# Timing of the state-space chunk pipeline and its first loads against the paired-product stream

A Trainium2 kernel in Tile, reviewed for correctness before it was run.

## The reference

~~~python
import math
import jax, jax.numpy as jnp
from jax import lax
import numpy as np
D_MODEL = 1024
BATCH = 1
SEQ = 1024
DEPTH = 1
ATT_HEADS = 16
ATT_KV_HEADS = 2
ATT_HEAD_DIM = 64
ATT_WIDTH = ATT_HEADS * ATT_HEAD_DIM
KV_WIDTH = ATT_KV_HEADS * ATT_HEAD_DIM
WINDOW = 128
ATT_BLOCK = 128
REL_BUCKETS = 32
REL_MAX_DIST = 128
SG_GROUPS = 8
SG_CHUNK = 128
SG_WIDTH = 1024
SG_GROUP_DIM = SG_WIDTH // SG_GROUPS
SSM_WIDTH = 2 * D_MODEL
SSM_HEAD_DIM = 64
SSM_HEADS = SSM_WIDTH // SSM_HEAD_DIM
SSM_GROUPS = 4
SSM_STATE = 128
SSM_CONV = 4
SSM_CHUNK = 128
SSM_CONV_DIM = SSM_WIDTH + 2 * SSM_GROUPS * SSM_STATE
N_BRANCHES = 3
IN_SIZES = (ATT_WIDTH, KV_WIDTH, KV_WIDTH, ATT_WIDTH,
            SG_WIDTH, SG_WIDTH, SG_WIDTH,
            SSM_WIDTH, SSM_CONV_DIM, SSM_HEADS,
            N_BRANCHES * D_MODEL)
IN_COLS = sum(IN_SIZES)
EPS = 1e-6
kernel_name = "hybrid_swa_sgu_ssd_gated_merge"
def _split_points():
    return [int(v) for v in np.cumsum(np.array(IN_SIZES))[:-1]]
def rms_norm(x, g):
    xf = x.astype(jnp.float32)
    y = xf * lax.rsqrt(jnp.mean(xf * xf, axis=-1, keepdims=True) + EPS)
    return (y * g.astype(jnp.float32)).astype(x.dtype)
def t5_causal_bucket(dist):
    max_exact = REL_BUCKETS // 2
    dist_f = jnp.maximum(dist, 1).astype(jnp.float32)
    large = max_exact + (jnp.log(dist_f / max_exact) / math.log(REL_MAX_DIST / max_exact)
                         * (REL_BUCKETS - max_exact)).astype(jnp.int32)
    large = jnp.minimum(large, REL_BUCKETS - 1)
    return jnp.where(dist < max_exact, dist, large)
def sliding_window_attention(q, k, v, sinks, rel_bias):
    bsz, seq = q.shape[:2]
    nb = seq // ATT_BLOCK
    grp = ATT_HEADS // ATT_KV_HEADS
    qb = q.reshape(bsz, nb, ATT_BLOCK, ATT_KV_HEADS, grp, ATT_HEAD_DIM) * (ATT_HEAD_DIM ** -0.5)
    def band(t):
        tb = t.reshape(bsz, nb, ATT_BLOCK, ATT_KV_HEADS, ATT_HEAD_DIM)
        prev = jnp.pad(tb, ((0, 0), (1, 0), (0, 0), (0, 0), (0, 0)))[:, :-1]
        return jnp.concatenate([prev, tb], axis=2)
    kk, vv = band(k), band(v)
    logits = jnp.einsum('bnqkgd,bnskd->bnkgqs', qb, kk).astype(jnp.float32)
    qi = jnp.arange(ATT_BLOCK, dtype=jnp.int32)[:, None]
    kj = jnp.arange(2 * ATT_BLOCK, dtype=jnp.int32)[None, :]
    dist = qi + ATT_BLOCK - kj
    in_window = (dist >= 0) & (dist < WINDOW)
    key_exists = (jnp.arange(nb)[:, None] > 0) | (kj >= ATT_BLOCK)
    mask = in_window[None] & key_exists[:, None, :]
    bias = rel_bias.astype(jnp.float32)[t5_causal_bucket(jnp.maximum(dist, 0))]
    bias = jnp.transpose(bias, (2, 0, 1)).reshape(ATT_KV_HEADS, grp, ATT_BLOCK, 2 * ATT_BLOCK)
    logits = jnp.where(mask[None, :, None, None], logits + bias[None, None], -jnp.inf)
    sink = sinks.astype(jnp.float32).reshape(ATT_KV_HEADS, grp)[None, None, :, :, None, None]
    m = jnp.maximum(jnp.max(logits, axis=-1, keepdims=True), sink)
    p = jnp.exp(logits - m)
    p = p / (jnp.sum(p, axis=-1, keepdims=True) + jnp.exp(sink - m))
    out = jnp.einsum('bnkgqs,bnskd->bnqkgd', p.astype(vv.dtype), vv)
    return out.reshape(bsz, seq, ATT_WIDTH)
def chunked_spatial_gate(u, v, ln_g, ln_b, w_s, b_s):
    bsz, seq = u.shape[:2]
    nc = seq // SG_CHUNK
    vf = v.astype(jnp.float32)
    mu = jnp.mean(vf, axis=-1, keepdims=True)
    var = jnp.mean(jnp.square(vf - mu), axis=-1, keepdims=True)
    vn = ((vf - mu) * lax.rsqrt(var + EPS) * ln_g.astype(jnp.float32) + ln_b.astype(jnp.float32)).astype(v.dtype)
    vc = vn.reshape(bsz, nc, SG_CHUNK, SG_GROUPS, SG_GROUP_DIM)
    causal = jnp.tril(jnp.ones((SG_CHUNK, SG_CHUNK), dtype=bool))
    w = jnp.where(causal[None], w_s, jnp.zeros_like(w_s))
    mixed = jnp.einsum('gts,bcsgd->bctgd', w, vc) + jnp.transpose(b_s)[None, None, :, :, None]
    return u * mixed.reshape(bsz, seq, SG_WIDTH)
def causal_depthwise_conv(x, w, b):
    ch = x.shape[-1]
    y = lax.conv_general_dilated(x, w[:, None, :].astype(x.dtype), window_strides=(1,),
                                 padding=[(SSM_CONV - 1, 0)],
                                 dimension_numbers=('NWC', 'WIO', 'NWC'),
                                 feature_group_count=ch)
    return y + b
def ssd_mixer(z, xbc, dt_raw, conv_w, conv_b, dt_bias, a_log, d_skip, norm_g):
    bsz, seq = z.shape[:2]
    nc = seq // SSM_CHUNK
    hpg = SSM_HEADS // SSM_GROUPS
    L = SSM_CHUNK
    xbc = jax.nn.silu(causal_depthwise_conv(xbc, conv_w, conv_b))
    gn = SSM_GROUPS * SSM_STATE
    xs = xbc[..., :SSM_WIDTH]
    b_in = xbc[..., SSM_WIDTH:SSM_WIDTH + gn]
    c_in = xbc[..., SSM_WIDTH + gn:]
    dt = jax.nn.softplus(dt_raw.astype(jnp.float32) + dt_bias.astype(jnp.float32))
    a = -jnp.exp(a_log.astype(jnp.float32))
    x_heads = xs.astype(jnp.float32).reshape(bsz, seq, SSM_HEADS, SSM_HEAD_DIM)
    xdt = (x_heads * dt[..., None]).reshape(bsz, nc, L, SSM_GROUPS, hpg, SSM_HEAD_DIM)
    bc = b_in.astype(jnp.float32).reshape(bsz, nc, L, SSM_GROUPS, SSM_STATE)
    cc = c_in.astype(jnp.float32).reshape(bsz, nc, L, SSM_GROUPS, SSM_STATE)
    a_dt = (dt * a).reshape(bsz, nc, L, SSM_GROUPS, hpg).transpose(0, 3, 4, 1, 2)
    a_cs = jnp.cumsum(a_dt, axis=-1)
    causal = jnp.tril(jnp.ones((L, L), dtype=bool))
    seg = a_cs[..., :, None] - a_cs[..., None, :]
    decay_in = jnp.exp(jnp.where(causal, seg, -jnp.inf))
    cb = jnp.einsum('bclgn,bcsgn->bcgls', cc, bc)
    y_diag = jnp.einsum('bcgls,bgjcls,bcsgjp->bclgjp', cb, decay_in, xdt)
    decay_to_end = jnp.exp(a_cs[..., -1:] - a_cs)
    states = jnp.einsum('bcsgn,bgjcs,bcsgjp->bcgjpn', bc, decay_to_end, xdt)
    chunk_decay = jnp.exp(a_cs[..., -1])
    def carry_state(h, inp):
        dec, st = inp
        return h * dec[..., None, None] + st, h
    init = jnp.zeros((bsz, SSM_GROUPS, hpg, SSM_HEAD_DIM, SSM_STATE), jnp.float32)
    _, prev = lax.scan(carry_state, init, (jnp.moveaxis(chunk_decay, -1, 0), jnp.moveaxis(states, 1, 0)))
    prev = jnp.moveaxis(prev, 0, 1)
    y_off = jnp.einsum('bclgn,bcgjpn,bgjcl->bclgjp', cc, prev, jnp.exp(a_cs))
    y = (y_diag + y_off).reshape(bsz, seq, SSM_HEADS, SSM_HEAD_DIM) + d_skip.astype(jnp.float32)[:, None] * x_heads
    y = y.reshape(bsz, seq, SSM_WIDTH) * jax.nn.silu(z.astype(jnp.float32))
    yg = y.reshape(bsz, seq, SSM_GROUPS, SSM_WIDTH // SSM_GROUPS)
    yg = yg * lax.rsqrt(jnp.mean(yg * yg, axis=-1, keepdims=True) + EPS)
    y = yg.reshape(bsz, seq, SSM_WIDTH) * norm_g.astype(jnp.float32)
    return y.astype(z.dtype)
def hybrid_layer(x, w_in, g_pre, g_post, rel_bias, sinks, sg_ln_g, sg_ln_b, sg_w, sg_b,
                 conv_w, conv_b, dt_bias, a_log, d_skip, ssm_norm_g,
                 w_br_att, w_br_sg, w_br_ssm, w_out):
    bsz, seq = x.shape[:2]
    h = rms_norm(x, g_pre)
    proj = jnp.einsum('bsd,dc->bsc', h, w_in)
    (q, k, v, z_a, u, v_s, z_s, z_m, xbc, dt_raw, gate_logits) = jnp.split(proj, _split_points(), axis=-1)
    q = q.reshape(bsz, seq, ATT_HEADS, ATT_HEAD_DIM)
    k = k.reshape(bsz, seq, ATT_KV_HEADS, ATT_HEAD_DIM)
    v = v.reshape(bsz, seq, ATT_KV_HEADS, ATT_HEAD_DIM)
    y_att = sliding_window_attention(q, k, v, sinks, rel_bias) * jax.nn.silu(z_a)
    y_sg = chunked_spatial_gate(u, v_s, sg_ln_g, sg_ln_b, sg_w, sg_b) * jax.nn.silu(z_s)
    y_ssm = ssd_mixer(z_m, xbc, dt_raw, conv_w, conv_b, dt_bias, a_log, d_skip, ssm_norm_g)
    gates = jax.nn.sigmoid(gate_logits.reshape(bsz, seq, N_BRANCHES, D_MODEL))
    merged = (gates[:, :, 0] * (y_att @ w_br_att)
              + gates[:, :, 1] * (y_sg @ w_br_sg)
              + gates[:, :, 2] * (y_ssm @ w_br_ssm))
    out = merged @ w_out
    return x + rms_norm(out, g_post)
def setup_inputs(seed: int = 0) -> dict:
    key = jax.random.key(seed)
    ks = jax.random.split(key, 24)
    f32 = jnp.float32
    nrm = lambda k, shape, s: (jax.random.normal(k, shape, f32) * s)
    dt0 = jnp.exp(jax.random.uniform(ks[12], (DEPTH, SSM_HEADS), f32, math.log(1e-3), math.log(1e-1)))
    return {
        "x": nrm(ks[0], (BATCH, SEQ, D_MODEL), 1.0),
        "w_in": nrm(ks[1], (DEPTH, D_MODEL, IN_COLS), D_MODEL ** -0.5),
        "norm_pre": 1.0 + nrm(ks[2], (DEPTH, D_MODEL), 0.02),
        "norm_post": 1.0 + nrm(ks[3], (DEPTH, D_MODEL), 0.02),
        "rel_bias": nrm(ks[4], (REL_BUCKETS, ATT_HEADS), 0.5),
        "att_sinks": nrm(ks[5], (DEPTH, ATT_HEADS), 0.5),
        "sg_ln_g": 1.0 + nrm(ks[6], (DEPTH, SG_WIDTH), 0.02),
        "sg_ln_b": nrm(ks[7], (DEPTH, SG_WIDTH), 0.02),
        "sg_w": nrm(ks[8], (DEPTH, SG_GROUPS, SG_CHUNK, SG_CHUNK), SG_CHUNK ** -0.5),
        "sg_b": 1.0 + nrm(ks[9], (DEPTH, SG_GROUPS, SG_CHUNK), 0.02),
        "ssm_conv_w": nrm(ks[10], (DEPTH, SSM_CONV, SSM_CONV_DIM), SSM_CONV ** -0.5),
        "ssm_conv_b": nrm(ks[11], (DEPTH, SSM_CONV_DIM), 0.02),
        "ssm_dt_bias": dt0 + jnp.log(-jnp.expm1(-dt0)),
        "ssm_a_log": jnp.log(jax.random.uniform(ks[13], (DEPTH, SSM_HEADS), f32, 1.0, 16.0)),
        "ssm_d": 1.0 + nrm(ks[14], (DEPTH, SSM_HEADS), 0.02),
        "ssm_norm_g": 1.0 + nrm(ks[15], (DEPTH, SSM_WIDTH), 0.02),
        "w_br_att": nrm(ks[16], (DEPTH, ATT_WIDTH, D_MODEL), ATT_WIDTH ** -0.5),
        "w_br_sg": nrm(ks[17], (DEPTH, SG_WIDTH, D_MODEL), SG_WIDTH ** -0.5),
        "w_br_ssm": nrm(ks[18], (DEPTH, SSM_WIDTH, D_MODEL), SSM_WIDTH ** -0.5),
        "w_out": nrm(ks[19], (DEPTH, D_MODEL, D_MODEL), D_MODEL ** -0.5),
    }
def reference(x, w_in, norm_pre, norm_post, rel_bias, att_sinks, sg_ln_g, sg_ln_b, sg_w, sg_b,
              ssm_conv_w, ssm_conv_b, ssm_dt_bias, ssm_a_log, ssm_d, ssm_norm_g,
              w_br_att, w_br_sg, w_br_ssm, w_out):
    for layer in range(DEPTH):
        x = hybrid_layer(x, w_in[layer], norm_pre[layer], norm_post[layer], rel_bias,
                         att_sinks[layer], sg_ln_g[layer], sg_ln_b[layer], sg_w[layer], sg_b[layer],
                         ssm_conv_w[layer], ssm_conv_b[layer], ssm_dt_bias[layer], ssm_a_log[layer],
                         ssm_d[layer], ssm_norm_g[layer],
                         w_br_att[layer], w_br_sg[layer], w_br_ssm[layer], w_out[layer])
    return x
_first_inputs = setup_inputs
def setup_inputs(seed=0):
    import zlib
    import numpy as np
    out = dict(_first_inputs(seed))
    spreads = {}
    factors = {}
    for name, (base, spread) in spreads.items():
        noise = np.random.default_rng([zlib.crc32(name.encode()), seed]).standard_normal(out[name].shape)
        drawn = base * np.exp(spread * noise) if base else spread * noise
        out[name] = __import__('jax').numpy.asarray(drawn.astype(out[name].dtype))
    for name, factor in factors.items():
        out[name] = (out[name] * factor).astype(out[name].dtype)
    return out
_narrow_inputs = setup_inputs
def setup_inputs(seed=0):
    out = dict(_narrow_inputs(seed))
    wider = {'norm_post': 4.78,
     'att_sinks': 12.0,
     'sg_ln_g': 12.0,
     'sg_ln_b': 12.0,
     'sg_b': 9.56,
     'ssm_conv_b': 4.03,
     'ssm_d': 9.44,
     'ssm_norm_g': 5.35}
    for name, times in wider.items():
        mean = out[name].mean()
        out[name] = (mean + times * (out[name] - mean)).astype(out[name].dtype)
    return out
_drawn_inputs = setup_inputs
def setup_inputs(seed=0):
    import zlib
    import numpy as np
    out = dict(_drawn_inputs(seed))
    spreads = {}
    factors = {'att_sinks': 9.983, 'rel_bias': 3.633}
    for name, (base, spread) in spreads.items():
        noise = np.random.default_rng([zlib.crc32(name.encode()), seed]).standard_normal(out[name].shape)
        drawn = base * np.exp(spread * noise) if base else spread * noise
        out[name] = __import__('jax').numpy.asarray(drawn.astype(out[name].dtype))
    for name, factor in factors.items():
        out[name] = (out[name] * factor).astype(out[name].dtype)
    return out
~~~

## The kernel before

This version produced NaN or inf:

~~~text
NonfiniteError: x_dr_94 has 16384 nan elements, 25%
~~~

Parts that the change does not touch are left out, as marked.

~~~python
import math
from contextlib import ExitStack
import numpy as np
import concourse.bass as bass
import concourse.tile as tile
from concourse import mybir
from concourse.masks import make_identity
from concourse._compat import with_exitstack
F32 = mybir.dt.float32
F32R = mybir.dt.float32r
AF = mybir.ActivationFunctionType
ALU = mybir.AluOpType
AX = mybir.AxisListType
PSUM = bass.MemoryType.PSUM
DRAM = bass.MemoryType.DRAM
P = 128
S = 1024
D = 1024
NB = S // P
KT = D // P
EPS = 1e-6
NEG = -1e30
NGATE = 2
NPY = 2
OFF = {}
# ... lines 26 to 32 left out
def hybrid_kernel(ctx, tc, t, out):
    nc = tc.nc
    V, A, G, T = nc.vector, nc.scalar, nc.gpsimd, nc.tensor
    ctx.enter_context(tc.manual_schedule(engines={mybir.EngineType.PE}))
    const = ctx.enter_context(tc.tile_pool(name="const", bufs=1))
    dram = ctx.enter_context(tc.tile_pool(name="dram", bufs=1, space=DRAM))
    wp = ctx.enter_context(tc.tile_pool(name="wp", bufs=1))
    ps_mm = ctx.enter_context(tc.tile_pool(name="ps_mm", bufs=3, space=PSUM))
    ps_tr = ctx.enter_context(tc.tile_pool(name="ps_tr", bufs=2, space=PSUM))
    ac_open = ExitStack()
    ps_ac = ac_open.enter_context(tc.tile_pool(name="ps_ac", bufs=3, space=PSUM))
    def psum(pool, tag):
        return pool.tile([P, 512], F32, name="ps_" + tag, tag=tag)
    ident = const.tile([P, P], F32, name="ident")
    make_identity(nc, ident)
    mhalf_row = const.tile([P, 64], F32, name="mhalf_row")
# ... lines 49 to 53 left out
    bst = const.tile([P, NB, 4, 8], F32, name="bst")
    ssum = const.tile([P, 32], F32, name="ssum")
    acs, etot, dth, edec = (const.tile([P, NB, 32], F32, name=nm) for nm in ("acs", "etot", "dth", "edec"))
    y_dr = dram.tile([32, P, S], F32, name="y_dr")
    gate_dr = dram.tile([24, P, S], F32, name="gate_dr")
    acs_dr = dram.tile([2 * P, P], F32, name="acs_dr")
    v_dr = dram.tile([P, NB, P], F32, name="v_dr")
    vs_dr = dram.tile([P, NB, D], F32, name="vs_dr")
    rs_dr = dram.tile([32, P], F32, name="rs_dr")
    x_dr, z_dr = (dram.tile([4, NB, P, 4, P], F32, name=nm) for nm in ("x_dr", "z_dr"))
    bc_dr = dram.tile([4, NB, P, 2, P], F32, name="bc_dr")
    uz_dr = dram.tile([8, P, S], F32, name="uz_dr")
# ... lines 66 to 70 left out
    def load_w(src, pool=wp, bufs=3, eng=V):
        n = src.shape[-1]
        raw = pool.tile([P, n], F32, name="raw", tag="raw", bufs=bufs)
        nc.sync.dma_start(out=raw, in_=src)
        hi = pool.tile([P, n], F32R, name="whi", tag="whi", bufs=bufs)
        lo = pool.tile([P, n], F32R, name="wlo", tag="wlo", bufs=bufs)
# ... lines 77 to 97 left out
    def tc_unit(srcs, lhs, evac, n, mid=None, lead=False):
        def run(ws):
# ... lines 100 to 104 left out
            for tt, k0, k1 in plan:
# ... lines 106 to 108 left out
                for kt in range(k0, k1):
                    if mid is not None and kt == KT // 2:
                        mid(tt)
                    whi, wlo = ws[kt // per]
# ... lines 113 to 120 left out
    class Stream:
# ... lines 122 to 128 left out
        def _step(self):
            while True:
                if self.cur is None:
# ... lines 132 to 135 left out
                    self.cur, self.loaded = self.loaded, None
                if self.loaded is None and self.units:
                    self.loaded = self._load()
                c = next(self.cur, None)
# ... lines 140 to 155 left out
    class PairStream:
        AHEAD = 4
        def __init__(self, pool, lhs):
            self.pool, self.lhs = pool, lhs
            self.units, self.raw, self.b, self.ops, self.slot = [], {}, {}, {}, None
            self.prepared = self.done = 0
            self.late = None
            self.waiting, self.active, self.begun = [], [], []
        def add(self, *units):
            self.units.extend(units)
        def _load(self, u, k):
            if u < len(self.units) and (u, k) not in self.raw:
                r = wp.tile([P, 1024], F32, name="raw", tag="raw", bufs=3)
# ... lines 169 to 172 left out
        def _sum(self, u, out, x, y, op):
# ... lines 174 to 178 left out
            else:
                b[out] = self.pool.tile([P, 512], F32, name="ts", bufs=2)
# ... lines 181 to 186 left out
        def _prepare(self, q):
# ... lines 188 to 204 left out
            if q % 2 == 0:
                self.slot = [wp.tile([P, 1024], F32R, name=n, tag=n, bufs=3) for n in ("whi", "wlo")]
# ... lines 207 to 212 left out
        def _work(self):
            for _ in range(2 if len(self.waiting) > 3 else 1):
                while self.waiting and len(self.active) < 2 and (len(self.begun) < 2 or self.begun[-2] not in self.active):
                    self.active.append(self.waiting.pop(0))
                    self.begun.append(self.active[-1])
# ... lines 218 to 220 left out
        def _step(self):
            n = 7 * len(self.units)
            if self.done >= n:
                return None
            while self.prepared < min(n, self.done + 1 + self.AHEAD):
                self._prepare(self.prepared)
                self.prepared += 1
            if self.prepared == self.done + 1:
                self._second()
            u, i = divmod(self.done, 7)
            hi, lo = self.ops.pop(self.done)
            o = psum(ps_ax, "ax") if self.done % 4 == 3 else psum(ps_mm, "mm")
            self.done += 1
            if i == 0:
                self.t = {}
# ... lines 236 to 242 left out
            def tmp(name):
                t[name] = self.pool.tile([P, 516], F32, name="tp", bufs=8)
                return t[name][:, 4:]
            def block(b, eng, name, x, op=ALU.add):
                d = t[name][:, 4:]
                if x is o:
                    eng.tensor_tensor(d, d, o, op=op)
                else:
                    eng.tensor_tensor(d, x, d, op=op)
                self.units[u][1](b, t[name])
            if i == 0:
                A.copy(tmp("s1"), o)
            elif i == 1:
                t["u2"] = self.pool.tile([P, 512], F32, name="tu", bufs=1)
# ... lines 257 to 265 left out
            elif i == 5:
                block(21, V, "u3", o, ALU.subtract)
            else:
                block(11, V, "s1", o)
            self._work()
# ... lines 271 to 275 left out
    edge = ph1.enter_context(tc.tile_pool(name="edge", bufs=1, side="right"))
    wcv = edge.tile([P, 120], F32, name="wcv")[:, 0:96].rearrange("p (t k) -> p t k", k=4)
    hp = ph1.enter_context(tc.tile_pool(name="hp", bufs=1, side="right"))
    hB = {(i, j): [hp.tile([P, 4, 512], F32R, name=f"h{i}{j}{part}") for part in range(2)]
# ... lines 280 to 284 left out
    vsp = tc.tile_pool(name="vsp", bufs=1)
    vsp_open = ExitStack()
    vsp = vsp_open.enter_context(vsp)
    def gate_unit(i):
        def evac(half, ps):
            for f in range(2):
                gt = vsp.tile([P, 256], F32, name="vst", bufs=3)
# ... lines 292 to 295 left out
    def vs_unit(qd):
        def evac(tt, o):
            vt = vsp.tile([P, 256], F32, name="vst", bufs=3)
# ... lines 299 to 305 left out
    if True:
        with tc.tile_pool(name="xp", bufs=1) as xp:
            gpre = xp.tile([P, D], F32, name="gpre")
            dtr = xp.tile([P, NB, 32], F32, name="dtr")
            dtb = xp.tile([P, 32], F32, name="dtb")
            alog = xp.tile([P, 32], F32, name="alog")
            def load_x(tt):
                xt = xp.tile([P, D], F32, name="xt", bufs=2)
                for i in range(1 if tt else 2):
                    f = slice(i * 512, (i + 1) * 512) if tt == 0 else slice(0, D)
                    nc.sync.dma_start(out=xt[:, f], in_=t["x"][tt * P:(tt + 1) * P, f])
                return xt
            def norm(tt, xt):
                sq = xp.tile([P, D], mybir.dt.bfloat16, name="sq", bufs=1)
                ss = xp.tile([P, 2], F32, name="ss", bufs=2)
# ... lines 321 to 323 left out
                rs = xp.tile([P, 1], F32, name="rs", bufs=2)
                V.tensor_tensor(rs, ss[:, 0:1], ss[:, 1:2], op=ALU.add)
                rsqrt(rs, rs, 1.0 / D)
                hh = xp.tile([P, D], F32, name="hh", bufs=3)
# ... lines 328 to 345 left out
            def first_w(i):
                wfirst.append(load_w(t["w_first"][i], xp, 4, G if i % 2 else V))
            with tc.manual_schedule(engines={mybir.EngineType.DVE, mybir.EngineType.Activation}):
                hh[0] = norm(0, xts.pop(0))
# ... lines 350 to 361 left out
            def first_evac(tt, o):
                vt = xp.tile([P, 384], F32, name="vt", bufs=3)
# ... lines 364 to 381 left out
            ones = xp.tile([P, P], F32, name="ones")
            V.memset(ones, 1.0)
            tri = xp.tile([P, P], F32, name="tri")
# ... lines 385 to 387 left out
            lowr = xp.tile([P, P], F32, name="lowr")
# ... lines 389 to 392 left out
            ab = xp.tile([P, n], F32, name="ab")
            V.scalar_tensor_tensor(ab, dtf, -1.0, dtf, op0=ALU.mult, op1=ALU.max)
            e = xp.tile([P, n], F32, name="e")
# ... lines 396 to 399 left out
            s2 = xp.tile([P, n], F32, name="s2")
# ... lines 401 to 408 left out
            aneg = xp.tile([P, 32], F32, name="aneg")
            A.activation(aneg, alog, AF.Exp)
            adt = xp.tile([P, NB, 32], F32, name="adt")
# ... lines 412 to 425 left out
            for i in range(2):
                ps = psum(ps_tr, "tr")
                T.transpose(ps[:, :P], flat(acs)[:, i * P:(i + 1) * P], ident)
                at = xp.tile([P, P], F32, name="at", bufs=2)
                A.copy(at, ps[:, :P])
                nc.sync.dma_start(out=acs_dr[i * P:(i + 1) * P, :], in_=at)
    with ExitStack() as es:
        ac = es.enter_context(tc.tile_pool(name="ac", bufs=1, reuse_waits="tile"))
        kk = [[ac.tile([P, S], F32R, name=f"k{i}{j}") for j in range(2)] for i in range(2)]
# ... lines 435 to 445 left out
        def q_unit(pr):
            def evac(half, ps):
                if half == 0:
                    qs[pr] = [ac.tile([P, S], F32R, name=f"q{i}", bufs=2) for i in range(2)]
# ... lines 450 to 458 left out
        def za_unit(pr):
            def evac(half, ps):
                if half == 0:
                    za[pr] = ac.tile([P, S], F32, name="za", bufs=2)
# ... lines 463 to 467 left out
        bias = ac.tile([P, 16, P], F32, name="bias")
        nc.sync.dma_start(out=bias, in_=t["rel"])
        sink = ac.tile([P, 128], F32, name="sink")[:, 0:16]
        bcast_load(sink, t["sinks"])
        own = ac.tile([P, 2, P], F32, name="own")
# ... lines 473 to 475 left out
        va = ac.tile([P, NB, P], F32, name="va", tag="yst", bufs=2)
        nc.sync.dma_start(out=va, in_=v_dr)
        vhl = [ac.tile([P, NB, P], F32R, name=f"v{i}") for i in range(2)]
# ... lines 479 to 484 left out
        def att_scores(n):
            pr, b0 = n // 4, (n % 4) * 2
            khi, klo = kk[pr // 4]
            s = ac.tile([P, 2, 2, P + 1], F32, name="s", bufs=3)
# ... lines 489 to 491 left out
            for i in range(2):
                pl = psum(ps_ac, "ac").rearrange("p (b k) -> p b k", b=2)
                for bb in range(2):
                    b = b0 + bb
                    k0 = max(b - 1, 0) * P
                    o = pl[:, bb, P:] if b == 0 else pl[:, bb, :]
                    lq = qs[pr][i][:, b * P:(b + 1) * P]
                    T.matmul(o, lhsT=lq, rhs=khi[:, k0:(b + 1) * P], start=True, stop=False)
                    T.matmul(o, lhsT=lq, rhs=klo[:, k0:(b + 1) * P], start=False, stop=True)
                if b0 == 0:
                    G.memset(s[:, 0, i, 0:P], NEG)
                    A.copy(s[:, 1, i, 0:P], pl[:, 1, 0:P])
                else:
                    A.copy(s[:, :, i, 0:P], pl[:, :, 0:P])
                V.copy_predicated(s[:, :, i, 0:P], own.bitcast(mybir.dt.uint32), pl[:, :, P:])
# ... lines 507 to 509 left out
            mx = ac.tile([P, 4], F32, name="mx", bufs=3)
            V.tensor_reduce(mx, s4, axis=AX.X, op=ALU.max, negate=True)
            p = ac.tile([P, 4, P + 1], F32, name="p", bufs=3)
            den = ac.tile([P, 4], F32, name="den", bufs=3)
# ... lines 514 to 518 left out
        def att_transpose(n):
# ... lines 520 to 524 left out
            full = [ac.tile([P, 4, P], F32R, name=f"pt{i}", bufs=2) for i in range(2)]
# ... lines 526 to 528 left out
            for i in range(2):
                cur = ac.tile([P, 4, P], F32R, name=f"pc{i}", bufs=1)
                prv = ac.tile([P, 4, P], F32R, name=f"pp{i}", bufs=1)
# ... lines 532 to 538 left out
        def att_values(n):
# ... lines 540 to 552 left out
            lo = ac.tile([64, 512], F32, name="lo", bufs=1)
            A.copy(lo, po[64:P, :])
            if n % 4 == 0:
                yst[pr] = ac.tile([P, S], F32, name="yst", bufs=2)
# ... lines 557 to 564 left out
        for n in range(32 + 3):
            if n < 32:
                att_scores(n)
                if n % 4 == 0:
                    if n // 4 + 1 < 8:
                        st.add(q_unit(n // 4 + 1), za_unit(n // 4 + 1))
                    else:
                        st.add(*[vs_unit(qd) for qd in range(2, 4)], *[gate_unit(i) for i in range(NGATE)])
            st.fill(2.6)
# ... lines 574 to 581 left out
    sop = es7.enter_context(tc.tile_pool(name="sop", bufs=1, side="right", reuse_waits="tile"))
    s2, s1, s4 = ([sop.tile([P, 4, 512], F32R, name=f"S{i}{part}") for part in range(2)] for i in (2, 1, 4))
# ... lines 584 to 588 left out
    with tc.tile_pool(name="bp", bufs=1, reuse_waits="tile") as bp:
        made = []
        for kt in range(5):
            if kt < 4:
                r = {}
                for ij, h in hB.items():
                    r[ij] = bp.tile([P, 512], F32, name="r%d%d" % ij)
                    V.tensor_tensor(r[ij], h[0][:, kt, :].bitcast(F32), h[1][:, kt, :].bitcast(F32), op=ALU.add)
                x1, x2, x4 = (bp.tile([P, 512], F32, name=f"x{i}", bufs=2) for i in (1, 2, 4))
                x3 = bp.tile([P, 512], F32, name="x3", bufs=4)
# ... lines 599 to 612 left out
    ep = es7.enter_context(tc.tile_pool(name="ep", bufs=1, side="right", reuse_waits="tile"))
    ap_open = ExitStack()
    ap = ap_open.enter_context(tc.tile_pool(name="ap", bufs=1, side="right", reuse_waits="tile"))
    ac_open.close()
    ps_ac = ctx.enter_context(tc.tile_pool(name="ps_a2", bufs=2, space=PSUM))
    ps_ax = ctx.enter_context(tc.tile_pool(name="ps_ax", bufs=1, space=PSUM))
    pst = PairStream(ep, lambda i, part, kt: blocks[i][part][:, kt, :])
    def gate_pair(n):
        def evac(b, d):
# ... lines 622 to 630 left out
    def z_pair(g, n):
        def silu(b, d):
            th = ap.tile([P, 512], F32, name="acc", bufs=2)
# ... lines 634 to 637 left out
        def evac(b, d):
            pst.waiting.append(silu(b, d[:, 4:]))
        return [t["w_zm"][2 * g + n][k] for k in range(2)], evac
    def zu_pair(g):
        us = {}
        def silu(half, d, u):
            th = ap.tile([P, 512], F32, name="acc", bufs=2)
            A.activation(th, d, AF.Tanh, scale=0.5)
            yield 1
            V.scalar_tensor_tensor(d, th, 1.0, d, op0=ALU.add, op1=ALU.mult)
            yield 1
            V.scalar_tensor_tensor(d, u, 0.5, d, op0=ALU.mult, op1=ALU.mult)
            nc.sync.dma_start(out=uz_dr[g, :, half * 512:(half + 1) * 512], in_=d)
        def evac(b, d):
            half, d = b // 10 - 1, d[:, 4:]
            if b in (12, 22):
                us[half] = d
            else:
                pst.waiting.append(silu(half, d, us.pop(half)))
        return [t["w_zu"][g][k] for k in range(2)], evac
    def conv_pair(g, n):
        held = {}
        def conv(half, k, d):
            ti = g * 4 + 2 * n + k if n < 2 else 16 + 4 * k + g
            body = d[:, 4:]
            acc = ap.tile([P, 512], F32, name="acc", bufs=2)
            A.activation(acc, body, AF.Identity, scale=wcv[:, ti, 3:4], bias=bcv[:, ti:ti + 1])
            yield 1
            for tap in range(3):
                V.scalar_tensor_tensor(acc, d[:, 1 + tap:513 + tap], wcv[:, ti, tap:tap + 1], acc,
                                       op0=ALU.mult, op1=ALU.add)
                if tap == 1:
                    yield 1
            yield 1
            A.activation(body, acc, AF.Tanh, scale=0.5)
            yield 1
            V.scalar_tensor_tensor(body, body, 1.0, acc, op0=ALU.add, op1=ALU.mult)
            if n < 2:
                store(x_dr, g, half, 2 * n + k, body)
            else:
                store(bc_dr, g, half, k, body)
        def evac(b, d):
            half, k = b // 10 - 1, b % 10 - 1
            if half == 1:
                held[k] = d
                return
            V.memset(d[:, 1:4], 0.0)
            d1 = held.pop(k)
            V.tensor_copy(d1[:, 1:4], d[:, 513:516])
            pst.waiting += [conv(0, k, d), conv(1, k, d1)]
        return [t["w_xbc"][3 * g + n][k] for k in range(2)], evac
    def hb(x, c, g):
        return x[:, c, g * 8:(g + 1) * 8].unsqueeze(2).broadcast_to([P, 8, 64])
    v8 = lambda x: x.rearrange("p (h d) -> p h d", h=8)
    v4 = lambda x: x.rearrange("p (j l) -> p j l", j=4)
    gates = iter(range((24 - NGATE) // 2))
    zu = iter(range(8))
    for g, kinds in enumerate(("xzxzxg", "xzxzxgg", "xzxzxgg", "xzxzxgg", "ggguuuuuuuug")):
        cv, z = iter((2, 0, 1)), iter(range(2))
        for kind in kinds:
            pst.add(conv_pair(g, next(cv)) if kind == "x" else z_pair(g, next(z)) if kind == "z"
                    else zu_pair(next(zu)) if kind == "u" else gate_pair(next(gates)))
    with tc.tile_pool(name="mp", bufs=1, reuse_waits="tile") as mp, tc.manual_schedule(
            engines={mybir.EngineType.DVE, mybir.EngineType.Activation, mybir.EngineType.Pool, mybir.EngineType.SP}):
        gmask = mp.tile([P, P], F32, name="gmask")
        V.memset(gmask, 0.25)
        G.affine_select(gmask, gmask, pattern=[[1, P]], compare_op=ALU.is_ge, fill=0.0, base=0,
                        channel_multiplier=-1)
        state = mp.tile([P, 512], F32, name="st")
        xs, bcs, zz, segs, eas = {}, {}, {}, {}, {}
        def load_x(n):
            xs[n] = mp.tile([P, 4, P], F32, name="xch")
            nc.sync.dma_start(out=xs[n], in_=x_dr[n // 8, n % 8])
            bcs[n] = mp.tile([P, 2, P], F32, name="bcch", bufs=2)
            nc.sync.dma_start(out=bcs[n], in_=bc_dr[n // 8, n % 8])
        def load_z(n):
            zz[n] = mp.tile([P, 4, P], F32, name="zch")
            nc.sync.dma_start(out=zz[n], in_=z_dr[n // 8, n % 8])
        def load_a(n):
            g, c = divmod(n, 8)
            rows = acs_dr[c * 32 + g * 8:c * 32 + g * 8 + 8, :]
            segs[n] = []
            for i in range(2):
                seg = mp.tile([P, 4, P], F32, name="seg", bufs=2)
                src = rows[i * 4:(i + 1) * 4].rearrange("h l -> (h l)").unsqueeze(0).broadcast_to([P, 4 * P])
                nc.sync.dma_start(out=seg.rearrange("p h l -> p (h l)"), in_=src)
                segs[n].append(seg)
            if c > 0:
                eas[n] = mp.tile([P, 4, P], F32, name="ea")
                for i in range(2):
                    src = rows.rearrange("(j i) l -> i j l", i=2)[i].unsqueeze(0).broadcast_to([64, 4, P])
                    nc.sync.dma_start(out=eas[n][i * 64:(i + 1) * 64], in_=src)
        def chunk(n):
            g, c = divmod(n, 8)
            seg = segs[n]
            def relu(i):
                for j in range(4):
                    A.activation(seg[i][:, j, :], seg[i][:, j, :], AF.Relu, scale=-1.0,
                                 bias=acs[:, c, g * 8 + i * 4 + j:g * 8 + i * 4 + j + 1])
            def local(i):
                V.tensor_tensor(seg[i], seg[i], gt.unsqueeze(1).broadcast_to([P, 4, P]), op=ALU.mult)
            x, bc = xs.pop(n), bcs.pop(n)
            bT, cT = bc[:, 0, :], bc[:, 1, :]
            pg = psum(ps_tr, "tr")
            T.matmul(pg[:, 0:P], lhsT=bT, rhs=cT, start=True, stop=True)
            T.transpose(pg[:, P:2 * P], bT, ident)
            px = psum(ps_tr, "tr")
            for j in range(4):
                T.transpose(px[:, j * P:(j + 1) * P], x[:, j, :], ident)
            gt = mp.tile([P, P], F32, name="gtm")
            V.tensor_tensor(gt, pg[:, 0:P], gmask, op=ALU.mult)
            b = mp.tile([P, P], F32, name="btok")
            V.tensor_copy(b, pg[:, P:2 * P])
            xd = mp.tile([P, 512], F32, name="xdt")
            V.tensor_tensor(v8(xd), v8(px), hb(dth, c, g), op=ALU.mult)
            y = mp.tile([P, 4, P], F32, name="y", bufs=2)
            for j in range(4):
                A.activation(y[:, j, :], x[:, j, :], AF.Copy, scale=dsk[:, g * 4 + j:g * 4 + j + 1])
            yield
            if c + 1 < NB:
                load_x(n + 1)
                xe = mp.tile([P, 512], F32, name="xde")
                G.tensor_tensor(v8(xe), v8(xd), hb(edec, c, g), op=ALU.mult)
            relu(0)
            yield
            A.activation(seg[0], seg[0], AF.Exp, scale=-1.0)
            relu(1)
            yield
            local(0)
            A.activation(seg[1], seg[1], AF.Exp, scale=-1.0)
            if c > 0:
                A.activation(eas[n], eas[n], AF.Exp)
            if g < 3:
                yield
            local(1)
            if c > 0:
                po = psum(ps_ac, "ac")
                for j in range(4):
                    js = slice(j * P, (j + 1) * P)
                    T.matmul(po[:, js], lhsT=state[:, js], rhs=cT, start=True, stop=True)
                t1 = mp.tile([P, 4, P], F32, name="t1")
                V.scalar_tensor_tensor(t1, v4(po), 0.5, eas.pop(n), op0=ALU.mult, op1=ALU.mult)
            if c + 1 < NB:
                pn = psum(ps_ac, "ac")
                T.matmul(pn, lhsT=b, rhs=xe, start=True, stop=True)
                if c == 0:
                    A.copy(state, pn)
                else:
                    G.tensor_tensor(v8(state), v8(state), hb(etot, c, g), op=ALU.mult)
            yield
            pd = psum(ps_ac, "ac")
            for h in range(8):
                r = slice((h % 2) * 64, (h % 2) * 64 + 64)
                T.matmul(pd[r, (h // 2) * P:(h // 2 + 1) * P], lhsT=xd[:, h * 64:(h + 1) * 64],
                         rhs=seg[h // 4][:, h % 4, :], start=True, stop=True)
            if 0 < c < NB - 1:
                V.tensor_tensor(state, state, pn, op=ALU.add)
            V.tensor_tensor(y, y, v4(pd), op=ALU.add)
            if c > 0:
                G.tensor_tensor(y, y, t1, op=ALU.add)
            if c + 1 < NB:
                load_a(n + 1)
            yield
            G.tensor_tensor(y, y, zz.pop(n), op=ALU.mult)
            yield
            if c + 1 < NB:
                load_z(n + 1)
            sq = mp.tile([P, 4, P], F32, name="t1")
            A.activation(sq, y, AF.Square)
            yield
            G.tensor_tensor(sq[:, 0:2, :], sq[:, 0:2, :], sq[:, 2:4, :], op=ALU.add)
            G.tensor_tensor(sq[:, 0, :], sq[:, 0, :], sq[:, 1, :], op=ALU.add)
            yield
            pn = psum(ps_tr, "tr")
            T.matmul(pn[:, 0:1], lhsT=sq[:, 0, :], rhs=one, start=True, stop=True)
            A.copy(ssum[:, n:n + 1], pn[:, 0:1])
            for j in range(4):
                A.activation(y[:, j, :], y[:, j, :], AF.Copy, scale=ng[:, g * 4 + j:g * 4 + j + 1])
            if g < 3:
                yield
            nc.sync.dma_start(out=y_dr[g * 4:(g + 1) * 4, :, c * P:(c + 1) * P].rearrange("j p s -> p j s"), in_=y)
        begin = {}
        for g in range(4):
            for c in range(NB):
                begin[45 + 49 * g + (6 if g < 3 else 5) * c] = g * 8 + c
        running = []
        while running or begin:
            if pst.done % 49 == 41 and pst.done // 49 < 4:
                n = pst.done // 49 * 8
                load_x(n)
                load_z(n)
                load_a(n)
            if pst.done in begin:
                running.append(chunk(begin.pop(pst.done)))
            running = [job for job in running if next(job, running) is not running]
            pst.run(1)
        V.tensor_scalar(ssum, ssum, 1.0 / 2048.0, EPS, op0=ALU.mult, op1=ALU.add)
        G.tensor_tensor(ssum, ssum, mhalf.broadcast_to([P, 32]), op=ALU.pow)
        rt = mp.tile([32, P], F32, name="gtm")
        ps = psum(ps_tr, "tr")
        T.transpose(ps[0:32, 0:P], ssum, ident)
        A.copy(rt, ps[0:32, 0:P])
        nc.sync.dma_start(out=rs_dr, in_=rt)
    with ExitStack() as es:
        gp = es.enter_context(tc.tile_pool(name="gp", bufs=1, reuse_waits="tile"))
        lng = gp.tile([P, 8], F32, name="lng")
        lnb = gp.tile([P, 8], F32, name="lnb")
        mv = gp.tile([P, NB, 2], F32, name="mv")
        rsv = gp.tile([P, NB], F32, name="rsv")
        ones = gp.tile([P, P], F32, name="ones")
        V.memset(ones, 1.0)
        nc.sync.dma_start(out=lng, in_=t["ln_g"])
        nc.sync.dma_start(out=lnb, in_=t["ln_b"])
        for c in range(NB):
            V.bn_aggr(mv[:, c, :], bst[:, c, :, 0:6])
        V.tensor_scalar(rsv, mv[:, :, 1], EPS, None, op0=ALU.add)
        G.tensor_tensor(rsv, rsv, mhalf.broadcast_to([P, NB]), op=ALU.pow)
        sg = {}
        def sg_load(g):
            gs = slice(g * P, (g + 1) * P)
            vg = gp.tile([P, NB, P], F32, name="vg", bufs=2)
            nc.sync.dma_start(out=vg, in_=vs_dr[:, :, gs])
            w = gp.tile([P, P], F32, name="sgw", bufs=2)
            nc.sync.dma_start(out=w, in_=t["sg_wT"][:, g, :])
            bb = gp.tile([P, P], F32, name="sgb", bufs=2)
            bcast_load(bb, t["sg_b"][gs])
            G.affine_select(w, w, pattern=[[1, P]], compare_op=ALU.is_ge, fill=0.0, base=0, channel_multiplier=-1)
            G.tensor_tensor(vg, vg, mv[:, :, 0:1].broadcast_to([P, NB, P]), op=ALU.subtract)
            V.tensor_tensor(vg, vg, rsv.unsqueeze(2).broadcast_to([P, NB, P]), op=ALU.mult)
            uz = gp.tile([P, S], F32, name="uz", bufs=2)
            nc.sync.dma_start(out=uz, in_=uz_dr[g])
            sg[g] = vg, w, bb, uz
        def sg_mix(g):
            vg, w, bb, uz = sg.pop(g)
            pw = psum(ps_tr, "tr")
            T.matmul(pw[:, 0:P], lhsT=ones, rhs=w, start=True, stop=True)
            V.scalar_tensor_tensor(bb, pw[:, 0:P], lnb[:, g:g + 1], bb, op0=ALU.mult, op1=ALU.add)
            for half in range(2):
                pm = psum(ps_ac, "ac")
                for j in range(4):
                    T.matmul(pm[:, j * P:(j + 1) * P], lhsT=vg[:, half * 4 + j, :], rhs=w, start=True, stop=True)
                yt = gp.tile([P, 4, P], F32, name="yts", bufs=2)
                V.scalar_tensor_tensor(yt, pm.rearrange("p (j s) -> p j s", j=4), lng[:, g:g + 1],
                                       bb.unsqueeze(1).broadcast_to([P, 4, P]), op0=ALU.mult, op1=ALU.add)
                ytf = yt.rearrange("p j s -> p (j s)")
                V.tensor_tensor(ytf, ytf, uz[:, half * 512:(half + 1) * 512], op=ALU.mult)
                nc.sync.dma_start(out=y_dr[24 + g, :, half * 512:(half + 1) * 512], in_=ytf)
        left = 7 * len(pst.units) - 4 - pst.done
        sg_load(0)
        for g in range(8):
            pst.run((left * (g + 1)) // 8 - (left * g) // 8)
            if g < 7:
                sg_load(g + 1)
            sg_mix(g)
    ap_open.close()
    py = ctx.enter_context(tc.tile_pool(name="py", bufs=1, reuse_waits="tile"))
    spare = {}
    def slot(n):
        if n in spare:
            return spare.pop(n)
        k = n % 12
        return [(py if k < NPY else pz).tile([P, S], F32R, name=f"y{i}", tag=f"y{i}_{k}") for i in range(2)]
    rsb = {}
    def load_y(n, eng=V):
        raw = (py if n % 4 < 2 else pz).tile([P, S], F32, name=f"yraw{n % 4 // 2}", bufs=2)
        nc.sync.dma_start(out=raw, in_=y_dr[n])
        if n < 16:
            if n % 4 == 0:
                rsb[0] = py.tile([P, S], F32, name="rsb", bufs=1)
                bcast_load(rsb[0], rs_dr[n // 4 * 8:n // 4 * 8 + 8, :].rearrange("c l -> (c l)"))
            G.tensor_tensor(raw, raw, rsb[0], op=ALU.mult)
        hi, lo = slot(n)
        A.copy(hi, raw)
        eng.tensor_tensor(lo, raw, hi.bitcast(F32), op=ALU.subtract)
        return hi, lo
    ys, pools, merged = {}, [], []
    def br_unit(un, dd):
        gi = (2, 2, 0, 1)[un]
        gt = {}
        def rhs(part, kt, half):
            return ys[un * 8 + kt][part][:, half * 512:(half + 1) * 512]
        def evac(half, ps):
            if half == 0:
                gt[0] = pools[0].tile([P, S], F32, name="gld", bufs=2)
                nc.sync.dma_start(out=gt[0], in_=gate_dr[gi * 8 + dd])
            fs = slice(half * 512, (half + 1) * 512)
            m = merged[dd][:, fs]
            if un == 0:
                V.scalar_tensor_tensor(m, gt[0][:, fs], 1.0, ps, op0=ALU.add, op1=ALU.mult)
            else:
                tm = pools[0].tile([P, 512], F32, name="tm", bufs=2)
                V.scalar_tensor_tensor(tm, gt[0][:, fs], 1.0, ps, op0=ALU.add, op1=ALU.mult)
                V.tensor_tensor(m, m, tm, op=ALU.add)
        return ct_unit(t["w_br"][un * 8 + dd], rhs, evac, (2, 4, 5, 6, 7, KT) if un == dd == 0 else (KT,))
    br = [br_unit(un, dd) for un in range(4) for dd in range(8)]
    for n in range(NPY):
        ys[n] = load_y(n)
    st.add(*br[:8])
    st.loaded = st._load()
    pst.run(4)
    es7.close()
    ph1.close()
    pz = ctx.enter_context(tc.tile_pool(name="pz", bufs=1, reuse_waits="tile"))
    pools.append(pz)
    for n in range(NPY, 12):
        spare[n] = slot(n)
    merged.extend(pz.tile([P, S], F32, name=f"mg{i}") for i in range(8))
    for n in range(NPY, 8):
        ys[n] = load_y(n)
    for un in range(4):
        st.fill(5.2 * 8)
        if un < 3:
            for n in range(un * 8 + 8, un * 8 + 16):
                ys[n] = load_y(n)
            st.add(*br[un * 8 + 8:un * 8 + 16])
            st.fill(5.2 * 8)
    st.drain()
    ms = []
    for kt in range(KT):
        hi, lo = slot(32 + kt)
        A.activation(hi, merged[kt], AF.Copy, scale=0.5)
        V.scalar_tensor_tensor(lo, merged[kt], 0.5, hi.bitcast(F32), op0=ALU.mult, op1=ALU.subtract)
        ms.append((hi, lo))
    def m_tc(part, kt, tt):
        return ms[kt][part][:, tt * P:(tt + 1) * P]
    gpost = pz.tile([P, D], F32, name="gpost", tag="gld", bufs=2)
    bcast_load(gpost, t["g_post"])
    ssq = pz.tile([P, NB, 4], F32, name="ssq")
    def o_unit(qd):
        def evac(tt, o):
            cs = slice(qd * 256, (qd + 1) * 256)
            sq = pz.tile([P, 256], F32, name="sqo", bufs=1)
            A.activation(sq, o, AF.Square, accum_out=ssq[:, tt, qd:qd + 1])
            V.tensor_tensor(merged[tt][:, cs], o, gpost[:, cs], op=ALU.mult)
            if qd < 3:
                return
            xt = py.tile([P, D], F32, name="xt2", tag="yraw0", bufs=2)
            nc.sync.dma_start(out=xt, in_=t["x"][tt * P:(tt + 1) * P, :])
            rs = pz.tile([P, 1], F32, name="rso", bufs=2)
            V.tensor_reduce(rs, ssq[:, tt, :], axis=AX.X, op=ALU.add)
            rsqrt(rs, rs, 1.0 / D)
            for i in range(2 if tt == NB - 1 else 1):
                f = slice(i * 512, (i + 1) * 512) if tt == NB - 1 else slice(0, D)
                V.scalar_tensor_tensor(merged[tt][:, f], merged[tt][:, f], rs, xt[:, f],
                                       op0=ALU.mult, op1=ALU.add)
                nc.sync.dma_start(out=out[tt * P:(tt + 1) * P, f], in_=merged[tt][:, f])
        return tc_unit([t["w_out"][qd][i] for i in range(2)], m_tc, evac, 256, lead=qd == 0)
    st.add(*[o_unit(qd) for qd in range(4)])
    st.drain()
def _buckets():
    dist = (np.arange(P)[:, None] - np.arange(P)[None, :]) % P
    large = 16 + (np.log(np.maximum(dist, 1) / 16.0) / math.log(8.0) * 16.0).astype(np.int64)
    return np.where(dist < 16, dist, np.minimum(large, 31))
def _layout(inp):
    a = {k: np.asarray(v) for k, v in inp.items()}
    w = a["w_in"][0]
    def cols(c0, n):
        return w[:, c0:c0 + n]
    def ct(m, tiles):
        return m.reshape(KT, P, tiles, P).transpose(2, 1, 0, 3).reshape(tiles, P, KT * P)
    def tcl(m, n):
        q = m.shape[1] // n
        return m.reshape(2, 4, P, q, n).transpose(3, 0, 2, 1, 4).reshape(q, 2, P, 4 * n)
    o = {}
    o["x"] = a["x"][0]
    first = np.concatenate([cols(OFF["vs"], 256), cols(OFF["v"], 128), cols(OFF["dt"], 32)], 1)
    o["w_first"] = first.reshape(4, 2, P, 416).transpose(0, 2, 1, 3).reshape(4, P, 832)
    o["w_vs"] = tcl(cols(OFF["vs"], 1024), 256)[1:]
# ... lines 1006 to 1037 left out
def kernel(**inputs):
# ... lines 1039 to 1043 left out
    for name, a in arrs.items():
        arrays[f"in_{name}_dram"] = a
        t[name] = nc.dram_tensor(f"in_{name}_dram", a.shape, mybir.dt.from_np(a.dtype), kind="ExternalInput").ap()
    out = nc.dram_tensor("out_0_dram", (S, D), F32, kind="ExternalOutput").ap()
# ... lines 1048 to 1052 left out
~~~

## The change

The kernel interleaves the chunked scan of the state-space branch with a stream of seven-product block multiplications, and uses the stream's product counter `pst.done` as its clock. The change moves the start of every chunk, and the first loads of each group, one product later. This lets the convolution jobs of a group store their slices to `x_dr` before the first chunk of that group reads them. The spacing between chunks and the lead of the loads over the start stay as they were.

~~~diff
--- before.py
+++ after.py
@@ -818,12 +818,12 @@
             nc.sync.dma_start(out=y_dr[g * 4:(g + 1) * 4, :, c * P:(c + 1) * P].rearrange("j p s -> p j s"), in_=y)
         begin = {}
         for g in range(4):
             for c in range(NB):
-                begin[45 + 49 * g + (6 if g < 3 else 5) * c] = g * 8 + c
+                begin[46 + 49 * g + (6 if g < 3 else 5) * c] = g * 8 + c
         running = []
         while running or begin:
-            if pst.done % 49 == 41 and pst.done // 49 < 4:
+            if pst.done % 49 == 42 and pst.done // 49 < 4:
                 n = pst.done // 49 * 8
                 load_x(n)
                 load_z(n)
                 load_a(n)
~~~

## The check

The check is the build for the chip, then a run in the instruction-level simulator with its race detector on. The run must end, and the outputs must be finite and agree with the reference within bounds. The ways it can end:

A. it passes
B. a data race: two accesses to the same memory (SBUF, PSUM or DRAM) that nothing orders, a PSUM bank conflict among them
C. a semaphore race: a wait that different increments can meet, or an increment or clear that is not ordered with a wait and can change what the wait sees
D. deadlock or hang: instructions wait on each other for ever, whether the build finds the cycle, the simulator stops, or the run times out
E. NaN or inf turns up in an output or on the way
F. wrong values: finite, but they differ from the reference by more than the check allows
G. a read of memory that was never written or still holds another tile's data, or an access out of bounds
H. the build refuses the kernel: no space, an operand or instruction that the hardware rules do not allow, or a check of the builder such as low-precision accumulation
I. the chip stops the program with an error

## The review, before the run

**The first loads of a group.** Each unit takes seven steps. `block(21, ...)` is at i = 5 and `block(11, ...)` at i = 6. Blocks 22 and 12 lie in hidden lines. The visible `held.pop(k)` and `us.pop(half)` need them earlier, and i = 3 and 4 fit. A convolution job has five segments, `_work` advances at most two jobs per round, and it makes two rounds if more than three jobs wait.

Group 0 is `"xzxzxg"`, so its last `x` unit is steps 28 to 34.
- The k = 1 jobs are appended at step 32 and store at step 36.
- The k = 0 jobs are appended at step 34, start at step 37 and store at step 41.

A load at `done == 41` therefore misses one of four slices, which is 16384 elements or 25%. That is the reported error exactly, so the model holds. At `done == 42` step 41 has been traced and both halves are stored. Later groups load at 91, 140 and 189, a full unit more after their last `x`. `z_dr` and `bc_dr` are stored earlier. This part is repaired.

**Counters.** `% 49 == 42` gives 42, 91, 140 and 189. `begin` runs from 46 to 88, 95 to 137, 144 to 186 and 193 to 228. Every key is met, because `pst.run(1)` moves one step.

**Slots reused across groups.** `load_z(8)` at 91 takes the single `zch` slot before chunk 7 (begun at 88) uses it at 94. The SP queue waits there for the Pool multiply. That multiply needs PE products 91 to 93, whose weights were prepared earlier. The distance is three steps, as before, and the earlier version built. `seg` waits similarly for the `pd` matmuls at 93. `xch` is read only in the first segment. No cycle found.

**PSUM and engine order.** The emitted instructions keep their operands, and Tile derives waits from traced order. No new unordered pair appears. `bst`, `acs`, `dth` and `edec` are complete before the loop.

**The tail: `uz_dr`.** This deserves the least trust, because Tile cannot order a read after a write that is traced later.
- Chunk 31 begins at 228. For g = 3 it has eight yields, so its ninth call is at 236 and the loop ends with `done` = 237.
- There are 6 + 7·3 + 12 = 39 units, so 273 steps. `left = 7 * len(pst.units) - 4 - pst.done` is 273 − 4 − 237 = 32, four steps per g.
- `sg_load(g + 1)` follows the run of iteration g, so `sg_load(k)` is traced at `done` = 237 + 4k.
- The `u` units are numbers 30 to 37. Unit u_k covers steps 210 + 7k to 216 + 7k.
- `zu_pair` queues its half-1 job at i = 5 and its half-0 job at i = 6. Each has three segments, and the store is in the last.

For k = 6 the blocks are at steps 257 and 258 and the stores at 259 and 260. `sg_load(6)` comes at `done` = 261, just in time.

For k = 7 the blocks are at steps 264 and 265 and the stores at 266 and 267. `sg_load(7)` is traced at `done` = 265, when only the first segment of the half-1 job exists. `nc.sync.dma_start(out=uz, in_=uz_dr[g])` then reads a `uz_dr[7]` that nothing has written. The later stores become writes after a read, so the load goes first and takes NaN. The multiply by `uz` would carry it into `y_dr[31]` and the output.

The older timing had `left` = 33 and this load at 264, so the fault was there too. The run stopped at `x_dr` before reaching it. The shift by one moves the load by one step, and about three are needed.

**Numerics.** No arithmetic changes, and finite values would be as before.

Chances: A 6%, B 1%, C 0.5%, D 2%, E 86%, F 1%, G 2%, H 1%, I 0.5%.

Forecast: E

## The result

The version produced NaN or inf.

~~~text
NonfiniteError: uz_dr_97 has 131072 nan elements, 100%
~~~

## The repair

A later version passed the same check. Against the failing version:

~~~diff
--- before.py
+++ after.py
@@ -686,19 +686,19 @@
             V.tensor_copy(d1[:, 1:4], d[:, 513:516])
             pst.waiting += [conv(0, k, d), conv(1, k, d1)]
         return [t["w_xbc"][3 * g + n][k] for k in range(2)], evac
     def hb(x, c, g):
         return x[:, c, g * 8:(g + 1) * 8].unsqueeze(2).broadcast_to([P, 8, 64])
     v8 = lambda x: x.rearrange("p (h d) -> p h d", h=8)
     v4 = lambda x: x.rearrange("p (j l) -> p j l", j=4)
     gates = iter(range((24 - NGATE) // 2))
     zu = iter(range(8))
-    for g, kinds in enumerate(("xzxzxg", "xzxzxgg", "xzxzxgg", "xzxzxgg", "ggguuuuuuuug")):
+    for g, kinds in enumerate(("xzxzxg", "xzxzxgg", "xzxzxgg", "xzxzxgg", "uuuuuuuugggg")):
         cv, z = iter((2, 0, 1)), iter(range(2))
         for kind in kinds:
             pst.add(conv_pair(g, next(cv)) if kind == "x" else z_pair(g, next(z)) if kind == "z"
                     else zu_pair(next(zu)) if kind == "u" else gate_pair(next(gates)))
     with tc.tile_pool(name="mp", bufs=1, reuse_waits="tile") as mp, tc.manual_schedule(
             engines={mybir.EngineType.DVE, mybir.EngineType.Activation, mybir.EngineType.Pool, mybir.EngineType.SP}):
         gmask = mp.tile([P, P], F32, name="gmask")
         V.memset(gmask, 0.25)
         G.affine_select(gmask, gmask, pattern=[[1, P]], compare_op=ALU.is_ge, fill=0.0, base=0,
~~~

## Why

**What the message counts.** `uz` is a `[P, S]` tile, and `nc.sync.dma_start(out=uz, in_=uz_dr[g])` reads 128 × 1024 = 131072 elements. The message "uz_dr_97 has 131072 nan elements, 100%" is therefore one whole slice with neither half written. The earlier message counts the same way: 16384 is a quarter of one `x_dr[n // 8, n % 8]` read.

**The fault.** Two sequences share the counter `pst.done`, and nothing in the printed code ties one to the other. The string `"ggguuuuuuuug"` decides when `zu_pair` stores to `uz_dr`. The `gp` loop decides when `sg_load` reads it, by splitting `left` into eight parts. A read traced before its write has no producer to wait for. The write traced later waits for the read, not the read for it, and the read takes memory that was never written, which the simulator fills with NaN.

**The stores.**
- The first four groups hold 6 + 7 + 7 + 7 = 27 units. Three `g` units follow, so u_k is unit 30 + k and takes steps 210 + 7k to 216 + 7k.
- Its `silu` jobs are queued at the last two steps, from `block(21, ...)` and `block(11, ...)`.
- Each job has two yields, and the store is in its third segment. If the jobs start at once, the stores are traced in steps 217 + 7k and 218 + 7k. A queue would not make them earlier.
- Both are traced when `done` reaches 219 + 7k.

**The loads.**
- Chunk 31 begins at 46 + 147 + 35 = 228. With `g` = 3 it has eight yields, so it ends on its ninth call, at 236, and the loop leaves `done` = 237.
- `left` is 7 × 39 − 4 − 237 = 32, four steps for each g. `sg_load(k)` is traced at 237 + 4k.

The margin is 237 + 4k − (219 + 7k) = 18 − 3k. It is 0 for k = 6 and −3 for k = 7. `sg_load(7)` comes at 265, while its stores come in steps 266 and 267. Both halves are missing, which gives 100%.

**What the change did.** It cleared the `x_dr` error; the later version with the same chunk timing passed. By the same arithmetic, the version before had `left` = 33 and this load at 264, so it held the same fault. Its run stopped at `x_dr`.

**The repair.** The only changed line turns the last string into `"uuuuuuuugggg"`. Now u_k is unit 27 + k, and its stores are traced by `done` = 198 + 7k. The margin becomes 39 − 3k, at least 18 steps, at k = 7. Every `uz_dr` read now follows its writes in trace order and waits for them. This is a cure, since no check is loosened. The counts stay at eight `u` and four `g`, so `left`, the `zu` iterator and the `gates` iterator are unaffected. The other lines shown in that diff are context.

**Not settled.** The message does not name the slice; g = 7 comes from the count. `_work`, `run` and `gate_pair` are partly or wholly left out, so the step numbers are a model. Both error sizes fit it. By the same count, loading each slice one trip later in the `gp` loop would also restore the order (not run).

## On a chip

It would do harm on a chip too: by the code's trace order, the load of the last slice precedes the stores, so it would take whatever the scratch DRAM held and put it into `y_dr[31]`, and so into the output. The NaN comes from the simulator's fill, so on a chip the result might be finite but wrong. No run on a chip is shown.

## The review in hindsight

The review forecast the right letter and named the right buffer. The deciding step was to follow the counter past the edited lines into the `gp` loop: "For k = 7 the blocks are at steps 264 and 265 and the stores at 266 and 267. `sg_load(7)` is traced at `done` = 265". It first calibrated its step model against the 25% of the earlier error. That figure alone bounds the last store from one side, since a store some steps later would also give 25%; the loads at 42, clean in the later version that passed, fix the other side.

It also saw that the fault predated the change and that one step could not mend it: "about three are needed". The margin of −3 agrees. The places of blocks 12 and 22, and the undelayed start of the `silu` jobs, were inferred, since those lines are left out. Neither weakens the result: a delayed job would store later still.

No real flaw shows in the part that decided the forecast.

## What to carry to other kernels

When scratch DRAM is written by one interleaved stream and read by another, the framework's own tracking makes a read wait for writes traced before it, not for writes traced later. Work out the trace step of every write and every read over the whole loop, and look at the trip with the smallest margin: here stores advanced seven steps per slice and loads four, so the margin shrank by three per slice and, by the count, fell below zero at the last one. When a change moves a shared counter to cure one early read, redo that count for every other buffer that depends on the same counter, because the first error can hide a later one.
